# A change to a kernel

A Trainium2 kernel in raw Bass. Each change is traced through the code before it is run; then its result is given, and at the end why.

## The inputs

From the reference program:

~~~python
D_MODEL = 1024
BATCH = 1
SEQ = 1024
DEPTH = 2
QBLOCK = 128
WINDOW = 128
EPS = 1e-6
ROPE_THETA = 10000.0
MLA_HEADS = D_MODEL // 128
MLA_Q_RANK = D_MODEL // 4
MLA_KV_RANK = D_MODEL // 8
MLA_NOPE = 64
MLA_ROPE = 32
MLA_V = 64
SWA_HEADS = D_MODEL // 128
SWA_KV_HEADS = SWA_HEADS // 4
SWA_HEAD_DIM = 64
FOX_HEADS = D_MODEL // 64
FOX_HEAD_DIM = 64
FOX_WIDTH = FOX_HEADS * FOX_HEAD_DIM
FORGET_BIAS_INIT = 2.0
EVEN_WIDTH = MLA_HEADS * MLA_V + SWA_HEADS * SWA_HEAD_DIM
EVEN_SPLITS = (MLA_Q_RANK, MLA_KV_RANK, MLA_ROPE, SWA_HEADS * SWA_HEAD_DIM,
               SWA_KV_HEADS * SWA_HEAD_DIM, SWA_KV_HEADS * SWA_HEAD_DIM, EVEN_WIDTH)
ODD_SPLITS = (FOX_WIDTH, FOX_WIDTH, FOX_WIDTH, FOX_HEADS, FOX_WIDTH)
N_EVEN = (DEPTH + 1) // 2
N_ODD = DEPTH // 2
DEPTH_2 = 1
MIX_WIDTH = D_MODEL
MLSTM_WIDTH = D_MODEL // 2
MLSTM_HEADS = 4
MLSTM_HEAD_DIM = MLSTM_WIDTH // MLSTM_HEADS
CHUNK = 64
CONV_WIDTH = 4
POOL_WIDTH = MIX_WIDTH - MLSTM_WIDTH
MEM_LEN = 256
def setup_inputs(seed=0):
    out = dict(first_inputs(seed))
    for name, value in second_inputs(seed + 1).items():
        if name != "x":
            out[name + "_2"] = value
    return out
def setup_inputs(seed=0):
    import zlib
    import numpy as np
    out = dict(_drawn_inputs(seed))
    spreads = {}
    factors = {'e_g_in': 3.056,
     'e_g_q_a': 8.0,
     'e_g_kv_a': 8.0,
     'e_sinks': 36.514,
     'b_i_2': 64.0,
     'head_norm_g_2': 4.912,
     'router_bias_2': 2.912,
     'ln_moe_b_2': 2.853,
     'o_g_in': 8.0,
     'o_b_f': 5.364,
     'pool_scale_2': 3.677}
    for name, (base, spread) in spreads.items():
        noise = np.random.default_rng([zlib.crc32(name.encode()), seed]).standard_normal(out[name].shape)
        drawn = base * np.exp(spread * noise) if base else spread * noise
        out[name] = __import__('jax').numpy.asarray(drawn.astype(out[name].dtype))
    for name, factor in factors.items():
        out[name] = (out[name] * factor).astype(out[name].dtype)
    return out
~~~

## The kernel

This version passes the check below. Parts that the changes do not touch are left out, as marked.

~~~python
from contextlib import ExitStack
import concourse.bass as bass
from concourse import mybir
F32 = mybir.dt.float32
BF16 = mybir.dt.bfloat16
I32 = mybir.dt.int32
U32 = mybir.dt.uint32
ALU = mybir.AluOpType
ACT = mybir.ActivationFunctionType
AXX = mybir.AxisListType.X
MUL, ADD, SUB, MAX, MIN = ALU.mult, ALU.add, ALU.subtract, ALU.max, ALU.min
S = 1024
D = 1024
NT = 8
# ... lines 15 to 42 left out
KW = 256
class Event:
    def __init__(self, sem, base=0):
        self.sem, self.base, self.n = sem, base, 0
# ... lines 47 to 60 left out
    def wait_ge(self, event, value):
        if value > self.seen.get(id(event), 0):
            self.eng.wait_ge(event.sem, event.base + value)
            self.seen[id(event)] = value
class Chain:
    def __init__(self, eng, sem):
        self.eng, self.sem, self.n = eng, sem, 0
# ... lines 68 to 72 left out
def program(nc, x, positions, e_g_in, e_w_in, e_g_q_a, e_w_q_up, e_g_kv_a, e_w_kv_up, e_sinks, e_w_out,
# ... lines 74 to 78 left out
    with ctx:
        def event(name):
            return Event(ctx.enter_context(nc.semaphore(name)))
        vec, act, pe, pool, sync = nc.vector, nc.scalar, nc.tensor, nc.gpsimd, nc.sync
        A = ctx.enter_context(nc.sbuf_tensor("arena", [128, 52920], F32))
        PS = ctx.enter_context(nc.psum_tensor("banks", [128, 4096], F32))
# ... lines 85 to 102 left out
        OT = area(32 * KW).rearrange("p (k s) -> p k s", k=8)
        WR = [area(16 * KW) for _ in range(4)]
        X0 = top[0]
        XB = [area(4 * KW) for _ in range(3)]
# ... lines 107 to 113 left out
        def bank(b, n=1):
            return PS[:, 512 * b:512 * (b + n)]
        def cols(buf, t):
            return buf[:, :, 128 * t:128 * t + 128]
        def tiled(buf, k):
            return buf.rearrange("p (k c) -> p k c", k=k)
# ... lines 120 to 159 left out
        V = Waits(vec)
        C = Waits(act)
        P = Waits(pe)
        G = Waits(pool)
        Y = Waits(sync)
        vs = Chain(vec, c_v.sem)
# ... lines 166 to 198 left out
        CQT, CKVT, KPT = OT[:, 6:8, :], OT[:, 5, :], OT[0:32, 4, :]
# ... lines 200 to 275 left out
        def turn_tile(src, n, b4=4, b5=5):
            for half in range(2):
                view = bank(b4 if half == 0 else b5)
                for j in range(4):
                    k = 4 * half + j
                    m = tr(view[:, 128 * j:128 * j + 128], src[:, 128 * k:128 * k + 128])
                m.then_inc(n.sem, 1)
# ... lines 283 to 291 left out
        def pe_entry():
            P.wait_ge(d_c, 16)
            P.wait_ge(const_done, 3)
            for i in range(NT + 2):
                if i < NT:
# ... lines 297 to 299 left out
                    turn_tile(XN[i % 2], x_turned)
# ... lines 301 to 323 left out
        def act_entry():
# ... lines 325 to 327 left out
            for i in range(NT + 2):
# ... lines 329 to 336 left out
                if i < NT:
                    C.wait_ge(x_turned, 2 * i + 1)
                    act.activation(HT[:, 0:4, 128 * i:128 * i + 128], tiled(bank(4), 4), ACT.Copy).then_inc(ht_a.sem, 1)
# ... lines 340 to 347 left out
        def dve_entry():
# ... lines 349 to 353 left out
            for i in range(NT + 3):
# ... lines 355 to 366 left out
                if i >= 3:
# ... lines 368 to 370 left out
                    vec.tensor_copy(OT[:, 6:8, 128 * t:128 * t + 128], tiled(tb[:, 0:256], 2))
# ... lines 372 to 434 left out
        def act_queries():
            meet(C, entry_over)
            for i in range(NT + 1):
                if i < NT:
# ... lines 439 to 441 left out
                    for n in range(2):
                        act.activation(qt[:, 384 * n:384 * n + 384], sb[:, 512 * n:512 * n + 384], ACT.Copy, scale=MSC)
                    act.activation(VM[:, i, :], gb, ACT.Copy, scale=0.5).then_inc(v_out.sem, 1)
                if i >= 1:
                    t = i - 1
                    C.wait_ge(q_turned, 2 * t + 1)
                    act.activation(QT8[0:96, 0:4, 128 * t:128 * t + 128], tiled(bank(4)[0:96, :], 4),
                                   ACT.Copy).then_inc(qt_a.sem, 1)
# ... lines 450 to 553 left out
        def act_attention(st, PT, filler):
            for s in range(st.n + 4):
# ... lines 556 to 564 left out
                if 1 <= s <= st.n:
                    i = s - 1
                    t = i % 16 // 2
                    for c in range(1 + t // 4):
                        if st.turn["p", i, c] % 2:
# ... lines 570 to 572 left out
                            act.activation(PT[i % 2][:, 512 * c:512 * c + w], bank(5)[:, 0:w],
                                           ACT.Copy).then_inc(pt_a.sem, 1)
                i = s - 3
                if 0 <= i < st.n and i % 2 and st.turn["o", i] % 2:
                    t = i % 16 // 2
                    st.turned(C, ("o", i))
                    act.activation(OT[:, i // 16, 128 * t:128 * t + 128], bank(5)[:, 0:128],
                                   ACT.Copy).then_inc(pt_a.sem, 1)
        def dve_attention(st, PT, gate, gate_ready, filler):
            for s in range(st.n + 4):
# ... lines 583 to 587 left out
                if 1 <= s <= st.n:
# ... lines 589 to 591 left out
                    vs(vec.reciprocal(at8[i % 6][:, 2:3], at8[i % 6][:, 1:2]))
# ... lines 593 to 611 left out
                if 0 <= i < st.n and i % 2 and st.turn["o", i] % 2 == 0:
                    t = i % 16 // 2
                    st.turned(V, ("o", i))
                    vec.tensor_copy(OT[:, i // 16, 128 * t:128 * t + 128], bank(4)[:, 0:128]).then_inc(pt_v.sem, 1)
# ... lines 616 to 623 left out
        PT_M = [OT[:, 6, :], OT[:, 7, :]]
# ... lines 625 to 664 left out
        def act_mla_unit(q, u):
            C.wait_ge(f_pe, mla.f + 10 * q + u + 1)
            zb = mla_bank(q, u)
            if u < 2:
                C.wait_ge(s_done, mla.s + 16 * (q - 1))
                for h in range(2):
                    m = act.activation(KA[2 * (q % 2) + h][0:64, 512 * u:512 * u + 512], zb[64 * h:64 * h + 64, :], ACT.Copy)
# ... lines 672 to 742 left out
        def act_swa_filler(u, b):
            C.wait_ge(f_pe, swa_f + u + 1)
            q, j = (u - 10) // 10, u % 10
            if u < 2:
                for g in range(2):
                    for h in range(2):
                        m = act.activation(KS[g][64 * h:64 * h + 64, 512 * u:512 * u + 512],
                                           bank(b)[64 * g:64 * g + 64, :], ACT.Copy)
                m.then_inc(f_a.sem, 1)
            elif u < 10:
                act.activation(VS[:, u - 2, :], bank(b)[:, 0:128], ACT.Copy, scale=0.5).then_inc(f_a.sem, 1)
            elif j < 2:
                C.wait_ge(ws_done, 8 * (q - 1))
                act.activation(QS[q % 2][:, 512 * j:512 * j + 512], bank(b), ACT.Copy, scale=0.125).then_inc(f_a.sem, 1)
# ... lines 757 to 824 left out
        def act_swa():
# ... lines 826 to 828 left out
            for s in range(32 + 3):
# ... lines 830 to 839 left out
                if 1 <= s <= 32:
# ... lines 841 to 845 left out
                    act.activation(tiled(PW[i % 4], 2)[:, :, lo:256], tiled(bank(4 + k % 2), 2)[:, :, lo:256],
                                   ACT.Copy).then_inc(sw_out.sem, 1)
                if s >= 3:
# ... lines 849 to 851 left out
                    act.activation(OT[:, 4 + i // 8, 128 * (i % 8):128 * (i % 8) + 128], bank(4 + k % 2)[:, 0:128],
                                   ACT.Copy).then_inc(sw_out.sem, 1)
                for u in swa_units(s)[1:]:
                    act_swa_filler(u, 7)
        def dve_swa():
# ... lines 857 to 859 left out
            for s in range(32 + 2):
# ... lines 861 to 878 left out
                if 1 <= s <= 32:
# ... lines 880 to 883 left out
                    vs(vec.reciprocal(a8[:, 6:8], a8[:, 4:6]))
# ... lines 885 to 890 left out
                    V.wait_ge(sw_pv, i + 1)
                    V.wait_ge(gate_done, swa_g + 8 * p + t + 1)
                    if i >= 2:
                        V.wait_ge(sw_turned, swa_turn["o", i - 2] + 1)
                    vs.done()
                    for h in range(2):
                        m = vec.scalar_tensor_tensor(OG[i % 2][:, 64 * h:64 * h + 64], bank(6)[:, 64 * h:64 * h + 64],
                                                     a8[:, 6 + h:7 + h], GT[p % 2][:, t, 64 * h:64 * h + 64], MUL, MUL)
                    m.then_inc(sw_gated.sem, 1)
                for u in swa_units(s)[1:]:
                    dve_swa_filler(u, 7)
        def sp_window():
            wi = e_w_in[0]
            Y.wait_ge(f_pe, swa_f)
            Y.wait_ge(pv_done, 64)
            load_k(w_skv, wi[:, 928:1184], d_w[1])
            load_k(w_g2, wi[:, 1696:2208], d_w[2])
            load_k(w_o1[0], e_w_out[0][:, 0:512], d_w[3])
            Y.wait_ge(f_pe, swa_f + 50)
            load_k(w_o1[1], e_w_out[0][:, 512:1024], d_w[0])
        class Step:
            def __init__(self, sq):
                self.eps, self.pow, self.xn = eps_done.block(NT), pow_done.block(NT), xn_done.block(NT)
                self.sq = sq_done.block(NT) if sq else None
                self.turn, self.a, self.v = x_turned.block(2 * NT), ht_a.block(NT), ht_v.block(NT)
                self.proj, self.res = proj_done.block(NT), res_done.block(NT)
        def load_tile(src, t, st):
            d = d_x[t % 3]
            load(XB[t % 3], src[128 * t:128 * t + 128, :], d)
        def x_landed(eng, base, t):
            eng.wait_ge(d_x[t % 3], base[t % 3] + 16 * (t // 3 + 1))
        def x_block():
            return [d.block(16 * n) for d, n in zip(d_x, (3, 3, 2))]
        x_entry = x_block()
        def pe_out(st, w, names, before, more=None, ahead=None):
            meet(P, before)
            for n in names:
                landed(P, n)
            for i in range(NT + 2):
                if i < NT:
                    sb = bank(2 * (i % 2), 2)
                    P.wait_ge(res_done, st.res + i - 1)
                    for n in range(2):
                        for k in range(NK):
                            m = mm(sb[:, 512 * n:512 * n + 512], OT[:, k, 128 * i:128 * i + 128], w[n][:, k, :], k == 0, k == 7)
                    m.then_inc(proj_done.sem, 1)
                elif i == NT and ahead is not None:
                    ahead()
                if 1 <= i <= NT:
                    P.wait_ge(xn_done, st.xn + i)
                    P.wait_ge(ht_a, st.a + i - 1)
                    P.wait_ge(ht_v, st.v + i - 1)
                    turn_tile(XN[(i - 1) % 2], x_turned)
                if i >= 2 and more is not None:
                    P.wait_ge(ht_a, st.a + i - 1)
                    P.wait_ge(ht_v, st.v + i - 1)
                    more(i - 2)
        def act_turned(st, t):
            C.wait_ge(x_turned, st.turn + 2 * t + 1)
            act.activation(HT[:, 0:4, 128 * t:128 * t + 128], tiled(bank(4), 4), ACT.Copy).then_inc(ht_a.sem, 1)
        def dve_turned(st, t):
            V.wait_ge(x_turned, st.turn + 2 * t + 2)
            vec.tensor_copy(HT[:, 4:8, 128 * t:128 * t + 128], tiled(bank(5), 4)).then_inc(ht_v.sem, 1)
        def act_out_rms(st, before, stored):
            meet(C, before)
            for i in range(NT + 1):
                if i < NT:
                    C.wait_ge(res_done, st.res + i + 1)
                    C.wait_ge(x_turned, st.turn + 2 * i - 2)
                    if stored is not None and i >= 2:
                        C.wait_ge(d_sn[i % 2], stored[i % 2] + 16 * (i // 2))
                    act.activation(XN[i % 2], XB[i % 3], ACT.Square, scale=1.0 / 32.0,
                                   accum_out=ent[i % 3][:, 0:1]).then_inc(sq_done.sem, 1)
                if i >= 1:
                    act_turned(st, i - 1)
        def dve_out_rms(st, before, xb, gains):
            meet(V, before)
            for i in range(NT + 1):
                if i < NT:
                    s, buf = ent[i % 3], XB[i % 3]
# ... lines 971 to 983 stand in the diff
                G.wait_ge(eps_done, st.eps + i + 1)
                root(s[:, 2:3], s[:, 1:2]).then_inc(pow_done.sem, 1)
        GN_O = scr(48, 1024)
        out1 = Step(True)
        g_out1 = d_g.block(16)
        x_out1 = x_block()
        s_out1 = [d.block(16 * n) for d, n in zip(d_sx, (3, 3, 2))]
        out1_over = over(res_done, xn_done, ht_a, ht_v, x_turned, proj_done)
        def sp_out1():
            meet(Y, swa_over)
            load(GN_O, row(o_g_in[0]), d_g)
            for t in range(3):
                load_tile(x[0], t, out1)
            for t in range(NT):
                Y.wait_ge(res_done, out1.res + t + 1)
                sync.dma_start(x1[128 * t:128 * t + 128, :], XB[t % 3]).then_inc(d_sx[t % 3].sem, 16)
                if t + 3 < NT:
                    Y.wait_ge(xn_done, out1.xn + t + 1)
                    Y.wait_ge(d_sx[t % 3], s_out1[t % 3] + 16 * (t // 3 + 1))
                    load_tile(x[0], t + 3, out1)
        def stored_all(eng):
            for d, n in x1_stored:
                eng.wait_ge(d, n)
        x1_stored = over(*d_sx)
        QA = [scr(4 * i, 1024) for i in range(4)]
        KF = [scr(16 + 4 * i, 1024) for i in range(4)]
        VG = [tiled(scr(32 + 8 * i, 2048), 8) for i in range(2)]
        PT_F = [scr(56, 1024), WR[0][:, 0:1024]]
        LC, NLC = XB[0], XB[1]
        bfc = stats(1)
        d_wf, d_bf = event("forget_weights_landed"), event("forget_bias_landed")
        wf_zero = event("gate_weights_zeroed")
        d_aug = [event(f"decay_rows_landed_{i}") for i in range(4)]
        ff_proj, ff_biased, ff_exp, decay_done = event("forget_projected"), event("forget_biased"), event("forget_exp"), event("decay_summed")
        for d in d_aug:
            d.block(32 * 4)
        fox = Attention(8, 12)
        fox_over = over(og_done, pt_a, pt_v, f_a, gate_done, p_turned, pv_done)
        def load_fox(p):
            wo_ = o_w_in[0]
            for j, at in enumerate((0, 1024, 2048, 3088)):
                load_k(fw[p][:, :, 128 * j:128 * j + 128], wo_[:, at + 128 * p:at + 128 * p + 128], d_w[1 + p % 3])
        def sp_fox_first():
            load(WF[:, :, 0:16], o_w_in[0][:, 3072:3088].rearrange("(k p) c -> p k c", p=128), d_wf)
            load(bfc[0:16, :], o_b_f[0].rearrange("(p a) -> p a", a=1), d_bf)
            load_fox(0)
            load_fox(1)
        def sp_fox():
            Y.wait_ge(proj_done, out1.proj + NT)
            load_fox(2)
            Y.wait_ge(decay_done, 2)
            for p in range(8):
                par = p % 2
                if p >= 2:
                    Y.wait_ge(s_done, fox.s + 16 * (p - 1))
                for h in range(2):
                    b = 2 * par + h
                    load(QA[b][64:65, :], LC[2 * p + h:2 * p + h + 1, :], d_aug[b])
                    load(KF[b][65:66, :], NLC[2 * p + h:2 * p + h + 1, :], d_aug[b])
                if p >= 1 and p + 2 < 8:
                    Y.wait_ge(f_pe, fox.f + 12 * p)
                    load_fox(p + 2)
            Y.wait_ge(f_pe, fox.f + 84)
            load_k(w_o2[0], o_w_out[0][:, 0:512], d_w[3])
            load_k(w_o2[1], o_w_out[0][:, 512:1024], d_w[1])
        def fox_q(p, h, t):
            return QA[2 * (p % 2) + h][0:66, 128 * t:128 * t + 128]
        def fox_k(p, h, b, w):
            return KF[2 * (p % 2) + h][0:66, b:b + w]
        def fox_v(p, h, b):
            return VG[p % 2][:, b, 64 * h:64 * h + 64]
        def fox_gate(p, h, t):
            return VG[p % 2][:, t, 128 + 64 * h:192 + 64 * h]
        def fox_gate_ready(p, t):
            return fox.g + 8 * p + t + 1
        FOX_BANKS = (0, 1, 6, 7)
        def fox_bank(q, j):
            return bank(7) if q else bank(FOX_BANKS[j % 4])
        def pe_forget(n):
            for k in range(NK):
# ... lines 1064 to 1088 left out
        def act_fox_filler(q, j):
# ... lines 1090 to 1094 left out
            if j < 4:
                w, n = j // 2, j % 2
                C.wait_ge(s_done, fox.s + 16 * (q - 1))
                for h in range(2):
                    m = act.activation((QA, KF)[w][2 * (q % 2) + h][0:64, 512 * n:512 * n + 512],
                                       zb[64 * h:64 * h + 64, :], ACT.Copy, scale=(0.125, 1.0)[w])
                m.then_inc(f_a.sem, 1)
            else:
                t = j - 4
                C.wait_ge(pv_done, fox.pv + 16 * (q - 1))
                act.activation(VG[q % 2][:, t, 0:128], zb[:, 0:128], ACT.Copy, scale=0.5)
# ... lines 1106 to 1196 left out
            def bank(self, key):
                return bank(6 + self.of[key][0] % 2)
# ... lines 1199 to 1212 left out
        CV = [(OT[:, 4, :], OT[:, 5, :]), (scr(4.5, 1024), scr(8.5, 1024))]
        VO = [tiled(XW[:, 0:2080], 8), tiled(scr(16.5, 2080), 8)]
        KTM = [tiled(OT[:, 6, :], 8), tiled(scr(24.625, 1024), 8)]
        WBC = [OT[:, 7, :], scr(37, 1024)]
# ... lines 1217 to 1331 left out
        def act_mix_prepare(h, j):
            if j == 1 or j == 2 and h:
                act_mix_tanh(h, j - 1)
            if j < 2:
                zb = zb_of(h, j)
                C.wait_ge(conv_done, (j, 2 - 2 * j)[h] if h < 2 else 2 * h - 1 + j)
                for n in range(2):
                    mix.made(C, ("qk"[j], h, n))
                    act.activation(zb[:, 3 + 512 * n:515 + 512 * n], mix.bank(("qk"[j], h, n)), ACT.Copy).then_inc(f_a.sem, 1)
            elif j < 6:
                C.wait_ge(hn_done, 8 * (h - 1))
                C.wait_ge(z_done, 8 * (h - 1))
                for t in (2 * j - 4, 2 * j - 3):
                    mix.made(C, ("vo", h, t))
                    zb = mix.bank(("vo", h, t))
                    act.activation(VO[h % 2][:, t, 0:128], zb[:, 0:128], ACT.Copy)
# ... lines 1348 to 1515 left out
        def act_mixer():
# ... lines 1517 to 1524 left out
            for s in range(32 + 3):
# ... lines 1526 to 1529 left out
                if s >= 3:
# ... lines 1531 to 1533 left out
                    act.activation(OT[:, h, 128 * t:128 * t + 128], bank(4)[:, 0:128], ACT.Copy).then_inc(hn_out.sem, 1)
# ... lines 1535 to 1543 left out
        def dve_chunk(i):
# ... lines 1545 to 1562 left out
            vs(vec.reciprocal(s[:, 0:1], s[:, 0:1]))
# ... lines 1564 to 1609 left out
                else:
                    dve_pools(s)
        def pool_mixer():
            for i in range(32):
                s = NUM[i % 5][:, 136:152]
                G.wait_ge(ch_eps, i + 1)
                root(s[:, 11:12], s[:, 10:11]).then_inc(ch_root.sem, 1)
        UP = [EX, XW[:, 0:1024]]
        UM = [ZB[0][:, 0:1024], ZB[1][:, 0:1024]]
        def pe_pools(s):
            for piece in POOLS.get(s, ()):
                g = piece[1]
                if piece[0] == "u":
                    n = piece[2]
                    landed(P, "pools")
                    ub = mix.free(piece)
                    for k in range(NK):
                        m = mm(ub, w_pin[:, k, 128 * g:128 * g + 128], HT[:, k, 512 * n:512 * n + 512], k == 0, k == 7)
                    m.then_inc(f_pe.sem, 1)
                else:
                    landed(P, "pool mix")
                    P.wait_ge(pool_in, 4 - g)
                    for n in range(2):
                        mm(mix.free(("pm", g, n)), w_pmix[:, g, :], UM[g % 2][:, 512 * n:512 * n + 512], True,
                           True).then_inc(f_pe.sem, 1)
        def act_pools(s):
            for piece in POOLS.get(s, ()):
                if piece[0] == "u":
                    g, n = piece[1:]
                    C.wait_ge(pool_in, 2 - g)
                    C.wait_ge(silu_done, 8)
                    if g % 2 == 0:
                        C.wait_ge(hn_done, 24)
                    mix.made(C, piece)
                    act.activation(UP[1 - g % 2][:, 512 * n:512 * n + 512], mix.bank(piece), ACT.Copy).then_inc(f_a.sem, 1)
        def dve_pools(s):
            for piece in POOLS.get(s - 1, ()):
                g = piece[1]
                if piece[0] == "pm":
                    V.wait_ge(z_done, 24)
                    for n in range(2):
                        mix.made(V, ("pm", g, n))
                        vec.tensor_scalar(OT[:, 4 + g, 512 * n:512 * n + 512], mix.bank(("pm", g, n)), PSC[:, g:g + 1],
                                          None, MUL).then_inc(f_v.sem, 1)
            for piece in POOLS.get(s - 1, ()):
                g = piece[1]
                if piece[0] == "u" and piece[2] == 1:
                    u, cur, sh = UP[1 - g % 2], UP[1 - g % 2], 1
                    win = 2 ** (g + 1)
                    mix.emptied(V, ("u", g, 1))
                    for n in range(g + 1):
                        o = (T0, T1)[n % 2]
                        vs(vec.tensor_copy(o[:, 0:sh], cur[:, 0:sh]))
                        vs(vec.tensor_tensor(o[:, sh:1024], cur[:, sh:1024], cur[:, 0:1024 - sh], ADD))
                        vs.done()
                        cur = o
                        sh *= 2
                    vs(vec.tensor_tensor(cur[:, 0:16], cur[:, 0:16], CST[:, C_IC + 16 * g:C_IC + 16 * g + 16], MUL))
                    vs.done()
                    if g < 2:
                        mix.made(V, ("pm", g + 2, 1))
                    vec.tensor_tensor(UM[g % 2][:, 0:16], cur[:, 0:16], u[:, 0:16], SUB)
                    vec.scalar_tensor_tensor(UM[g % 2][:, 16:1024], cur[:, 16:1024], 1.0 / win, u[:, 16:1024], MUL,
                                             SUB).then_inc(pool_in.sem, 1)
        lnst = [stats(18) for _ in range(3)]
        GN_L, BN_L = scr(44, 1024), scr(48, 1024)
        def dve_layer_stats(s, buf, eps=LN_EPS):
            for h in range(2):
                vs(vec.bn_stats(s[:, 6 * h:6 * h + 6], buf[:, 512 * h:512 * h + 512]))
            vs.done()
            vs(vec.bn_aggr(s[:, 12:14], s[:, 0:12]))
            vs.done()
            vec.tensor_scalar(s[:, 14:15], s[:, 13:14], eps, None, ADD).then_inc(eps_done.sem, 1)
        def dve_out_ln(st, before, xb, gains, stored, per=16):
            meet(V, before)
            for i in range(NT + 2):
                if i < NT:
                    s, buf = lnst[i % 3], XB[i % 3]
                    V.wait_ge(proj_done, st.proj + i + 1)
                    x_landed(V, xb, i)
# ... lines 1690 to 1695 stand in the diff
                    if i >= 2:
                        V.wait_ge(d_sn[i % 2], stored[i % 2] + per * (i // 2))
                    xn = XN[i % 2]
                    vs(vec.tensor_scalar(xn, buf, s[:, 12:13], s[:, 15:16], SUB, MUL))
                    vs.done()
# ... lines 1701 to 1708 stand in the diff
                if t == NT - 1 and ahead is not None:
                    ahead()
                act_turned(st, t)
        def pool_ln(st):
            for i in range(NT):
                s = lnst[i % 3]
                G.wait_ge(eps_done, st.eps + i + 1)
                root(s[:, 15:16], s[:, 14:15]).then_inc(pow_done.sem, 1)
        def sp_out_ln(st, src, *dst):
            for t in range(NT):
                Y.wait_ge(xn_done, st.xn + t + 1)
                for d in dst:
                    sync.dma_start(d[128 * t:128 * t + 128, :], XN[t % 2]).then_inc(d_sn[t % 2].sem, 16)
                if t + 3 < NT:
                    load_tile(src, t + 3, st)
        out3 = Step(False)
        g_out3 = d_g.block(32)
        x_out3 = x_block()
        s_out3 = [d.block(16 * 4) for d in d_sn]
        x3_stored = over(*d_sn)
        out3_over = over(res_done, xn_done, ht_a, ht_v, x_turned, proj_done)
        def sp_out3():
            meet(Y, mix_over)
            for d, n in x2_stored:
                Y.wait_ge(d, n)
            load(GN_L, row(ln_mix_g_2[0]), d_g)
            load(BN_L, row(ln_mix_b_2[0]), d_g)
            for t in range(3):
                load_tile(x2, t, out3)
            load(MEM, mem_2[0].rearrange("(t p) c -> p t c", p=128), d_mem)
            load_k(wx[0], w_xkv_2[0][:, 0:512], d_w[0])
            load_k(wx[1], w_xkv_2[0][:, 512:1024], d_w[2])
            sp_out_ln(out3, x2, x3)
        MEM = tiled(scr(0, 2048), 2)
        MT = tiled(scr(8, 2048), 8)
        KX = tiled(scr(16, 2048), 8)
        VX = tiled(scr(24, 2048), 2)
        PX = [scr(32, 1024), scr(36, 1024)]
        PXT = [scr(40, 1024), scr(44, 1024)]
        OX = [scr(48, 1024), XB[0]]
        ent8 = [stats(12) for _ in range(3)]
        d_mem = d_aug[2].again()
        xs_done, xm_done, xe_done = event("cross_scores"), event("cross_max"), event("cross_exponentials")
        mem_turned, mem_a = event("memory_turned"), event("memory_out_by_act")
        mem_turned.block(4)
        mem_a.block(4)
        px_turned, px_a, px_v = mem_turned.again(), mem_a.again(), event("cross_out_by_dve")
        xv_done, xo_done = event("cross_values"), event("cross_scaled")
        ox_turned, ox_a, ox_v = event("cross_rows_turned"), event("cross_rows_out_by_act"), event("cross_rows_out_by_dve")
        order = [(("k", j, c), "a") for j in range(2) for c in range(4)]
        order += [(("v", j, t), "v") for j in range(2) for t in range(2)]
        order += [(("q", j, c, n), "a") for j in range(2) for c in range(4) for n in range(2)]
        xu = Units(order)
        for e in (xs_done, xm_done, xe_done, px_a, px_v, ox_a, ox_v):
            e.block(NT)
        for e in (px_turned, ox_turned, xv_done, xo_done):
            e.block(2 * NT)
        cross_over = over(ox_a, ox_v, ox_turned, px_a, px_v, xo_done, xv_done)
        def sp_cross():
            meet(Y, out3_over)
            load_k(wx[2], w_xkv_2[0][:, 1024:1536], d_w[3])
            load_k(wx[3], w_xkv_2[0][:, 1536:2048], d_w[1])
            xu.made(Y, ("k", 0, 3))
            load_k(wq[0], w_xq_2[0][:, 0:512], d_w[0])
            xu.made(Y, ("k", 1, 3))
            load_k(wq[1], w_xq_2[0][:, 512:1024], d_w[2])
            xu.made(Y, ("v", 0, 1))
            load_k(w_o4[0], w_xo_2[0][:, 0:512], d_w[3])
            xu.made(Y, ("v", 1, 1))
            load_k(w_o4[1], w_xo_2[0][:, 512:1024], d_w[1])
        def pe_cross_keys(j, c):
            landed(P, f"memory {j}")
            kb = xu.free(("k", j, c))
            for k in range(NK):
                m = mm(kb[:, 0:256], wx[j][:, k, 128 * c:128 * c + 128], MT[:, k, :], k == 0, k == 7)
            m.then_inc(f_pe.sem, 1)
        def pe_cross_ahead():
            P.wait_ge(d_mem, 16)
            P.wait_ge(ht_a, out3.a + 7)
            P.wait_ge(ht_v, out3.v + 7)
            for t in range(2):
                P.wait_ge(mem_a, 2 * t)
                turn_tile(MEM[:, t, :], mem_turned)
            P.wait_ge(mem_a, 4)
            for c in range(2):
                pe_cross_keys(0, c)
        def pe_cross():
            meet(P, out3_over)
            for j in range(2):
                for c in range(4):
                    if (j, c) > (0, 1):
                        pe_cross_keys(j, c)
            for j in range(2):
                landed(P, f"memory {2 + j}")
                for t in range(2):
                    vb = xu.free(("v", j, t))
                    for k in range(NK):
                        m = mm(vb, MT[:, k, 128 * t:128 * t + 128], wx[2 + j][:, k, :], k == 0, k == 7)
                    m.then_inc(f_pe.sem, 1)
            for j in range(2):
                landed(P, f"cross {j}")
                for c in range(4):
                    for n in range(2):
                        qb = xu.free(("q", j, c, n))
                        for k in range(NK):
                            m = mm(qb, wq[j][:, k, 128 * c:128 * c + 128], HT[:, k, 512 * n:512 * n + 512], k == 0, k == 7)
                        m.then_inc(f_pe.sem, 1)
            xu.emptied(P, ("q", 1, 3, 1))
            xu.emptied(P, ("v", 1, 1))
            for s in range(NT + 3):
                if s < NT:
                    P.wait_ge(xe_done, s - 1)
                    sc = bank(2 * (s % 2), 2)
                    for h in range(4):
                        for k in range(2):
# ... lines 1824 to 1844 stand in the diff
                    P.wait_ge(px_a, t + 1)
                    P.wait_ge(px_v, t + 1)
                    for h2 in range(2):
                        P.wait_ge(xo_done, 2 * t - 1 + h2)
                        for h in (2 * h2, 2 * h2 + 1):
                            for k in range(2):
                                m = mm(bank(6 + h2)[:, 256 * (h % 2):256 * (h % 2) + 256],
# ... lines 1852 to 1857 stand in the diff
                    C.wait_ge(mem_turned, 2 * t + half + 1)
                    act.activation(MT[:, 4 * half:4 * half + 4, 128 * t:128 * t + 128], tiled(bank(4 + half), 4),
                                   ACT.Copy).then_inc(mem_a.sem, 1)
        def act_cross():
            meet(C, out3_over)
            for j in range(2):
                for c in range(4):
                    xu.made(C, ("k", j, c))
                    act.activation(KX[:, 4 * j + c, :], xu.bank(("k", j, c))[:, 0:256], ACT.Copy).then_inc(f_a.sem, 1)
            for j in range(2):
                for c in range(4):
                    for n in range(2):
                        xu.made(C, ("q", j, c, n))
# ... lines 1871 to 1876 stand in the diff
                    sc, e = bank(2 * (s % 2), 2), ent8[s % 3]
                    for h in range(4):
                        m = act.activation(PX[s % 2][:, 256 * h:256 * h + 256], sc[:, 256 * h:256 * h + 256], ACT.Exp,
                                           bias=e[:, h:h + 1], accum_out=e[:, 4 + h:5 + h])
                    m.then_inc(xe_done.sem, 1)
                if s >= 3:
# ... lines 1883 to 1893 stand in the diff
                V.wait_ge(d, n)
            for j in range(2):
                for t in range(2):
                    xu.made(V, ("v", j, t))
                    vec.tensor_copy(VX[:, t, 512 * j:512 * j + 512], xu.bank(("v", j, t))).then_inc(f_v.sem, 1)
            for s in range(NT + 3):
                if s < NT:
# ... lines 1901 to 1918 stand in the diff
                    V.wait_ge(ox_turned, 2 * t - 2)
                    vs.done()
                    for h2 in range(2):
                        V.wait_ge(xv_done, 2 * t + h2 + 1)
                        for h in (2 * h2, 2 * h2 + 1):
# ... lines 1924 to 1929 stand in the diff
        s_out4 = [d.block(32 * 4) for d in d_sn]
        x4_stored = over(*d_sn)
        r_done = event("routed")
        out4_over = over(res_done, xn_done, ht_a, ht_v, x_turned, proj_done, r_done)
        RW = tiled(scr(0, 128), 8)
        RBs = scr(0.5, 16)
        IO = scr(0.5625, 128)
        d_r = d_aug[3].again()
        WD = [scr(24, 2048), scr(32, 2048)]
        d_d = [d.again() for d in d_aug[0:2]]
        def load_expert(e):
            buf = wgu[e]
            load_k(buf[:, :, 0:256], w_gate_2[0][e], d_w[turns[e % 4]])
            load_k(buf[:, :, 256:512], w_up_2[0][e], d_w[turns[e % 4]])
        def load_down(e):
            load_k(tiled(WD[e % 2], 2), w_down_2[0][e], d_d[e % 2])
        def sp_out4():
            xu.made(Y, ("q", 1, 3, 1))
            load_expert(0)
            load_expert(1)
            meet(Y, cross_over)
            for d, n in x3_stored:
                Y.wait_ge(d, n)
            load(GN_L, row(ln_x_g_2[0]), d_g)
            load(BN_L, row(ln_x_b_2[0]), d_g)
            for t in range(3):
                load_tile(x3, t, out4)
            load(RW, router_w_2.rearrange("(k p) c -> p k c", p=128), d_r)
            load(RBs, row(router_bias_2), d_r)
            load(IO, cst[:, C_N:C_N + 128], d_r)
            load_down(0)
            load_down(1)
            sp_out_ln(out4, x3, x4, x5)
            Y.wait_ge(proj_done, out4.proj + NT)
            load_expert(2)
            load_expert(3)
        def pe_route(t):
            P.wait_ge(d_r, 48)
            for k in range(NK):
                m = mm(bank(6)[:, 16 * t:16 * t + 16], HT[:, k, 128 * t:128 * t + 128], RW[:, k, :], k == 0, k == 7)
            m.then_inc(r_done.sem, 1)
        r_at = [288]
        def rt(n):
            r_at[0] += n
            assert r_at[0] <= 24 * KW
            return SCR[:, r_at[0] - n:r_at[0]]
        SCO, SEL_, GWt, CH = rt(128), rt(128), rt(128), rt(128)
        M1, N1, M2, N2, TT = [rt(32) for _ in range(5)]
        GM = rt(8)
        EQ, NE, IGr, FR = rt(32), rt(32), rt(32), rt(16)
        BT, RK = rt(384), rt(128)
        ONE = rt(128)
        PRE, POS = rt(144), rt(128)
        SLOT, TMP, FAR = rt(128), rt(128), rt(128)
        D12, COL, LO, G12, MXC = rt(16), rt(16), rt(16), rt(16), rt(1)
        TOK, GSL = rt(8), rt(32)
        ROW, BLK = rt(2048), rt(512)
        r_exp, r_chosen, r_counted, r_row, r_idx, r_index = (
            event("router_exp"), event("chosen"), event("counted"), event("slot_row"), event("slots_counted"), event("slots_known"))
        flag_done, r_grow, r_gs, gs_done = event("flag_known"), event("slot_gate_row"), event("slot_gates_summed"), event("slot_gates_known")
        def v3(a, c):
            return a.rearrange("p (t c) -> p t c", c=c)
        def act_route():
            C.wait_ge(r_done, NT)
            act.activation(SCO, bank(6)[:, 0:128], ACT.Exp, scale=-1.0).then_inc(r_exp.sem, 1)
        def pe_route_slots():
            P.wait_ge(r_chosen, 1)
            mm(bank(7)[:, 0:128], CST[:, C_TR:C_TR + 128], CH, True, True)
            mm(bank(7)[:, 128:256], ONE, CH, True, True).then_inc(r_counted.sem, 1)
            for j in range(16):
                P.wait_ge(r_row, j + 1)
                m = mm(bank(6)[:, 0:32], ROW[:, 128 * j:128 * j + 128], BLK[:, 32 * j:32 * j + 32], j == 0, j == 15)
            m.then_inc(r_idx.sem, 1)
        def pe_slot_gates():
            P.wait_ge(r_index, 2)
            for j in range(16):
                P.wait_ge(r_grow, j + 1)
                m = mm(bank(6)[:, 0:32], ROW[:, 128 * j:128 * j + 128], BLK[:, 32 * j:32 * j + 32], j == 0, j == 15)
            m.then_inc(r_gs.sem, 1)
        def dve_route():
# ... lines 2010 to 2013 left out
            vs(vec.reciprocal(SCO, SCO))
# ... lines 2015 to 2106 left out
            vs(vec.reciprocal(GM, GM))
# ... lines 2108 to 2131 left out
        OTf = [OT[:, k, :] for k in range(8)]
# ... lines 2133 to 2230 left out
        def act_moe_turned(e):
            for b in range(2):
# ... lines 2233 to 2235 left out
                act.activation(XT[e % 2][:, 0:4, part(e, b)], tiled(bank(4)[:, 0:4 * w], 4), ACT.Copy).then_inc(xt_a.sem, 1)
# ... lines 2237 to 2293 left out
        def sp_all():
# ... lines 2295 to 2298 left out
            load(OT, x4.rearrange("(t p) c -> p t c", p=128), fb_x4)
# ... lines 2300 to 2306 left out
            for t in range(NT):
                sync.dma_start(x5[128 * t:128 * t + 128, :], OT[:, t, :]).then_inc(fb_st.sem, 16)
# ... lines 2309 to 2334 left out
        def act_all():
            for i in range(128):
# ... lines 2337 to 2341 left out
                act.activation(HF[i % 2], bank(4 + i % 2)[:, 0:256], ACT.Copy).then_inc(fb_tc.sem, 1)
        def dve_all():
            V.wait_ge(d_put, 512)
            V.wait_ge(fb_x4, 16)
            for i in range(128):
# ... lines 2347 to 2351 left out
                vf(vec.reciprocal(hs[:, 256:512], hs[:, 256:512]))
# ... lines 2353 to 2358 left out
                vec.tensor_tensor(OT[:, t, :], OT[:, t, :], bank(2 * (i % 2), 2), ADD).then_inc(fb_add.sem, 1)
# ... lines 2360 to 2531 left out
~~~

## The check

Each version is built for the chip and then run in the instruction-level simulator with its race detector on. The run must end, and the outputs must be finite and agree with the reference within bounds. A version can fail by a data race, a semaphore race, a deadlock, NaN or inf, wrong values, a read of memory that it has not written, or a refusal by the build. The simulator fills memory that was never written with NaN and refuses most reads of bytes that still belong to an earlier tile.

## Change 1, to the kernel above

~~~diff
--- before.py
+++ after.py
@@ -971,13 +971,14 @@
                     V.wait_ge(proj_done, st.proj + i + 1)
                     x_landed(V, xb, i)
                     vec.tensor_tensor(buf, buf, bank(2 * (i % 2), 2), ADD).then_inc(res_done.sem, 1)
+                if i >= 1:
+                    dve_turned(st, i - 1)
+                if i < NT:
                     V.wait_ge(sq_done, st.sq + i + 1)
                     vec.tensor_scalar(s[:, 1:2], s[:, 0:1], EPS, None, ADD).then_inc(eps_done.sem, 1)
                     V.wait_ge(d_g, gains)
                     V.wait_ge(pow_done, st.pow + i + 1)
                     vec.scalar_tensor_tensor(XN[i % 2], buf, s[:, 2:3], GN_O, MUL, MUL).then_inc(xn_done.sem, 1)
-                if i >= 1:
-                    dve_turned(st, i - 1)
         def pool_rms(st):
             for i in range(NT):
                 s = ent[i % 3]
@@ -1690,6 +1691,9 @@
                     vec.scalar_tensor_tensor(buf, buf, ALPHA, bank(2 * (i % 2), 2), MUL, ADD).then_inc(res_done.sem, 1)
                     V.wait_ge(res_done, st.res + i + 1)
                     dve_layer_stats(s, buf)
+                if 1 <= i <= NT:
+                    dve_turned(st, i - 1)
+                if i < NT:
                     V.wait_ge(d_g, gains)
                     V.wait_ge(pow_done, st.pow + i + 1)
                     V.wait_ge(x_turned, st.turn + 2 * i - 2)
@@ -1701,8 +1705,6 @@
                     vs(vec.tensor_tensor(xn, xn, GN_L, MUL))
                     vs.done()
                     vec.tensor_tensor(xn, xn, BN_L, ADD).then_inc(xn_done.sem, 1)
-                if 1 <= i <= NT:
-                    dve_turned(st, i - 1)
         def act_out_ln(st, before, ahead=None):
             meet(C, before)
             for t in range(NT):
@@ -1824,21 +1826,11 @@
                             m = mm(sc[:, 256 * h:256 * h + 256], OT[:, 2 * h + k, 128 * s:128 * s + 128], KX[:, 2 * h + k, :],
                                    k == 0, k == 1)
                     m.then_inc(xs_done.sem, 1)
-                if s >= 3:
-                    t = s - 3
-                    P.wait_ge(xo_done, 2 * t + 2)
-                    P.wait_ge(px_a, min(t + 2, NT))
-                    P.wait_ge(px_v, min(t + 2, NT))
-                    P.wait_ge(ox_a, t)
-                    P.wait_ge(ox_v, t)
-                    turn_tile(OX[t % 2], ox_turned)
                 if 1 <= s <= NT:
                     t = s - 1
                     P.wait_ge(xe_done, t + 1)
-                    P.wait_ge(ox_a, t - 2 + (t >= 2))
-                    P.wait_ge(ox_v, t - 2 + (t >= 2))
-                    P.wait_ge(px_a, t)
-                    P.wait_ge(px_v, t)
+                    P.wait_ge(ox_a, t - 2)
+                    P.wait_ge(ox_v, t - 2)
                     turn_tile(PX[t % 2], px_turned)
                 if 2 <= s <= NT + 1:
                     t = s - 2
@@ -1852,6 +1844,14 @@
                                        PXT[t % 2][:, 256 * h + 128 * k:256 * h + 128 * k + 128],
                                        VX[:, k, 256 * h:256 * h + 256], k == 0, k == 1)
                         m.then_inc(xv_done.sem, 1)
+                if s >= 3:
+                    t = s - 3
+                    P.wait_ge(xo_done, 2 * t + 2)
+                    P.wait_ge(px_a, min(t + 3, NT))
+                    P.wait_ge(px_v, min(t + 3, NT))
+                    P.wait_ge(ox_a, t)
+                    P.wait_ge(ox_v, t)
+                    turn_tile(OX[t % 2], ox_turned)
         def act_cross_ahead():
             for t in range(2):
                 for half in range(2):
@@ -1871,6 +1871,11 @@
                         act.activation(OT[:, 4 * j + c, 512 * n:512 * n + 512], xu.bank(("q", j, c, n)), ACT.Copy,
                                        scale=1.0 / 16.0).then_inc(f_a.sem, 1)
             for s in range(NT + 3):
+                if 1 <= s <= NT:
+                    t = s - 1
+                    C.wait_ge(px_turned, 2 * t + 1)
+                    C.wait_ge(xv_done, 2 * t - 2)
+                    act.activation(PXT[t % 2][:, 0:512], bank(4), ACT.Copy).then_inc(px_a.sem, 1)
                 if s < NT:
                     C.wait_ge(xm_done, s + 1)
                     C.wait_ge(px_turned, 2 * s - 2)
@@ -1883,11 +1888,6 @@
                     t = s - 3
                     C.wait_ge(ox_turned, 2 * t + 1)
                     act.activation(OT[:, 0:4, 128 * t:128 * t + 128], tiled(bank(4), 4), ACT.Copy).then_inc(ox_a.sem, 1)
-                if 1 <= s <= NT:
-                    t = s - 1
-                    C.wait_ge(px_turned, 2 * t + 1)
-                    C.wait_ge(xv_done, 2 * t - 2)
-                    act.activation(PXT[t % 2][:, 0:512], bank(4), ACT.Copy).then_inc(px_a.sem, 1)
         def dve_cross():
             meet(V, out3_over)
             for d, n in x3_stored:
@@ -1901,18 +1901,14 @@
                     V.wait_ge(xs_done, s + 1)
                     vec.tensor_reduce(ent8[s % 3][:, 0:4], tiled(bank(2 * (s % 2), 2), 4), AXX, MAX,
                                       negate=True).then_inc(xm_done.sem, 1)
-                if s >= 3:
-                    t = s - 3
-                    V.wait_ge(ox_turned, 2 * t + 2)
-                    vec.tensor_copy(OT[:, 4:8, 128 * t:128 * t + 128], tiled(bank(5), 4)).then_inc(ox_v.sem, 1)
                 if 1 <= s <= NT:
                     t = s - 1
                     e = ent8[t % 3]
-                    V.wait_ge(xe_done, t + 1)
-                    vs(vec.reciprocal(e[:, 8:12], e[:, 4:8]))
                     V.wait_ge(px_turned, 2 * t + 2)
                     V.wait_ge(xv_done, 2 * t - 2)
                     vec.tensor_copy(PXT[t % 2][:, 512:1024], bank(5)).then_inc(px_v.sem, 1)
+                    V.wait_ge(xe_done, t + 1)
+                    vs(vec.reciprocal(e[:, 8:12], e[:, 4:8]))
                 if 2 <= s <= NT + 1:
                     t = s - 2
                     e = ent8[t % 3]
@@ -1924,6 +1920,10 @@
                             m = vec.tensor_scalar(OX[t % 2][:, 256 * h:256 * h + 256],
                                                   bank(6 + h2)[:, 256 * (h % 2):256 * (h % 2) + 256], e[:, 8 + h:9 + h], None, MUL)
                         m.then_inc(xo_done.sem, 1)
+                if s >= 3:
+                    t = s - 3
+                    V.wait_ge(ox_turned, 2 * t + 2)
+                    vec.tensor_copy(OT[:, 4:8, 128 * t:128 * t + 128], tiled(bank(5), 4)).then_inc(ox_v.sem, 1)
         out4 = Step(False)
         g_out4 = d_g.block(32)
         x_out4 = x_block()
~~~

### Trace

1. Hunks in order.
   - `dve_out_rms`: `dve_turned(st, i - 1)` (bank 5, HT, `x_turned`, `ht_v`) moves between the residual add and the eps/XN work.
   - `dve_out_ln`, two hunks: the same copy moves between `dve_layer_stats` and the XN work.
   - PE of the cross loop: the OX turn moves from before the PX turn to after the value products, and its `px_a`/`px_v` level becomes `min(t + 3, NT)`. The PX turn waits for `ox_*` at `t - 2` and loses `px_a`/`px_v` at `t`.
   - ACT: the PXT copy (bank 4, `px_a`) moves before Exp.
   - DVE: the PXT copy (bank 5, `px_v`) moves before the reciprocal, and the `ox_v` copy moves last.

2. `dve_out_rms`: can the earlier turned copy deadlock? At i=1, DVE waits for `x_turned` 2. PE turns tile 0 on `xn_done` 1, which DVE gave in trip 0, and `ht_*` 0. At i=4 it needs 8: PE needs `xn_done` 4, `ht_v` 3 and `ht_a` 3, all from trip 3 or earlier. At i=8 it needs 16, with `xn_done` 8 given in trip 7. PE's products for i need only `res_done` i-1. There is no cycle.

3. Does anything rely on `ht_v` implying XN of that trip? PE names `xn_done` separately, and the loads wait for `xn_done`. Square waits for `x_turned` 2i-2 before reusing XN. That holds.

4. `dve_out_ln`: `bn_aggr` is followed by `vs.done()`, then eps; the copy touches neither `s` nor `buf`. At i=NT, `pe_cross_ahead` asks for `ht_v` 7, given in DVE trip 7 still after the add of tile 7, so banks 2 and 3 have been read as before. `s` and `buf` are bound in the first `if i < NT`. The store wait at i=2 needs tile 0's store, triggered by `xn_done` 1. This closes too.

5. Cross loop, deadlock question, middle trip s=5. PE turns PX 4 on `xe_done` 5 (ACT trip 4) and `ox_*` 2 (trip 4). ACT and DVE copy PXT 4 once `xv_done` is 6, tile 2, from PE trip 4. The values of tile 3 need `px_*` 4 and `xo_done` 5 and 6, tile 2, from DVE trip 4. The OX turn of tile 2 needs `px_*` 5, given after this trip's PX turn. At s=10, `min(10, 8)` is 8. All are reachable.

6. Who protects banks 4 and 5 before the PX turn? `turn_tile` writes bank 4, then bank 5. In trip 5, the preceding turn is OX 1 in trip 4, covered by `ox_*` 2. That OX turn waited for `px_*` 4, covering PX 3. Steady state holds.

7. First trips: at s=1 PE turns PX 0, with no OX turn. At s=2 it turns PX 1 on `P.wait_ge(xe_done, t + 1)`, value 2, and `ox_*` at -1, which waits for nothing. No `px_*` wait has occurred: the values step at s=1 is skipped, and at s=2 it comes after the turn. Is the copy out of PX 0 ordered some other way?

8. ACT half: in trip 1 the bank 4 copy precedes Exp 1, whose completion gives `xe_done` 2. The PSUM page of the Trainium skill calls ScalarE's queue strict FIFO, so bank 4 appears covered.

9. DVE half: trip 1 is the reduce of s=1 giving `xm_done` 2, then `vec.tensor_copy(PXT[t % 2][:, 512:1024], bank(5))` giving `px_v` 1. Exp 1 waits for `xm_done` 2 and `px_turned` 0. Neither includes the bank 5 copy. Scores 2 wait only for `xe_done` 1. Thus PE may write PX 1 into bank 5 while DVE reads PX 0; nothing orders the pair.

10. The next trip repeats it. At s=3 PX 2 waits for `xe_done` 3. Trip 2's values step saw only `px_v` 1, while the bank 5 copy of PX 1 gives `px_v` 2. Exp 2 depends on reduce 2, which DVE issues before that copy. This is open too. From s=4 the OX turn of the previous trip supplies the wait. Likely timing favours DVE finishing first, but that is no ordering. The Trainium skill's PSUM page says a TensorE write and a VectorE read on one bank and quadrant together raise a collision, and asks for semaphore guarding by bank.

11. Other reuses: Exp s waits for `px_turned` 2s-2, freeing PX[s % 2]; OX writes wait for `ox_turned` 2t-2; the reciprocal still precedes `vs.done()` and scaling. These hold.

12. The waits admit no cycle, and the data path is otherwise intact. The unordered bank 5 read and write at s=2 and s=3 is the first fault expected, as a race detector report.

Verdict before the run: it fails with a data race (chance of passing: 7 in 100).

### Result

The version failed with a data race.

~~~text
PsumBankConflict: PSUM bank conflict (core 0): PE WRITE(banks) and the earlier DVE READ(banks) both use PSUM bank 5, partitions 0-31, and nothing orders them: the earlier instruction is DVE instruction #2175 and engine PE is only synchronized with DVE instructions through #2174.
Prior Instruction I-17267 : DVE TensorCopy wait:S[memory_turned]>=6 out=[dt.float32@arena_set+46592:[[52920, 128], [1, 512]]] in=[dt.float32@banks_set+2560:[[4096, 128], [1, 512]]]  update:S[cross_out_by_dve]++1
Current Instruction I-8093 :  PE Matmult out=[dt.float32@banks_set+2560:[[4096, 128], [1, 128]]] in=[dt.float32@arena_set+51200:[[52920, 128], [1, 128]], dt.float32@arena_set+45568:[[52920, 128], [1, 128]]] start_tensor_calc=True stop_tensor_calc=True is_transpose=True tile_size=(128, 128) tile_position=(0, 0) 
~~~

## Trying a fix

Step 9 found this. The reader is the PX 0 copy: `wait:S[memory_turned]>=6` is base 4 plus `2 * t + 2` at t=0. DVE #2175 gives `px_v` 1; PE is synchronized only through #2174, presumably the reduce. Step 10's PX 2 case needs the same wait: `px_v` at t in the PX turn.

~~~diff
--- before.py
+++ after.py
@@ -1832,4 +1832,5 @@
                     P.wait_ge(ox_a, t - 2)
                     P.wait_ge(ox_v, t - 2)
+                    P.wait_ge(px_v, t)
                     turn_tile(PX[t % 2], px_turned)
                 if 2 <= s <= NT + 1:
~~~

The turn of PX t now follows DVE's copy of PX t-1 out of bank 5, at s=2 and s=3 too. That copy belongs to DVE trip s-1 and needs only PE work through trip s-1, so no cycle arises. Bank 4 stays ordered because Exp t follows ACT's copy of PX t-1. The order of all turns and copies chosen by the change remains. The residual risk is a later fault in left-out code. Chance of passing: 91 in 100.

The patched version passed the check.

The pass confirms that the bank 5 pair was the fault and that `px_v` alone orders it; the patched version was not run on a chip. The patch cures it. Its wait takes effect at s=2 and s=3. From s=4 the previous trip's OX turn has already asked for the same count, so no reordering of the change is given up. The s=3 opening was not reported in a run of its own.

## Why change 1 failed

The rule comes from the message and the Trainium skill's PSUM page: accesses by two engines to one bank and quadrant need semaphore ordering. Before the change, the waits for `px_a` and `px_v` at t in the PX turn gave it at s=2, and from s=3 the OX turn ahead of it in the trip had already asked for the same count. That page says an overlap on a chip raises `PSUM_COLLISION` and corrupts reads, so a chip is exposed too. Whether timing makes them overlap is not run.

The trace in hindsight. The forecast was right. Step 9 decided it: "Neither includes the bank 5 copy" is the edge missing at s=2, and the message names that pair. Step 10's second opening at s=3 also recounts, and the patched version closes it, since its wait there is for 2. Step 8's doubt about bank 4 closes by the FIFO rule; the patched version restores no `px_a` wait in the PX turn and passes, which agrees. Step 10's remark that timing favours DVE is a guess that no run shows. The pass, with all the moved copies kept, supports the closures in steps 2 to 6 and 11 as far as the simulator checks.

To carry over. When a reordering of a software pipeline drops a wait because a later stage's wait covers the same PSUM bank, run the first trips by hand, where that later stage has not yet executed, and check each consuming engine separately.
